# A change to a kernel

A Trainium2 kernel in raw Bass. Each change is traced through the code before it is run; then its result is given, and at the end why.

## The inputs

From the reference program:

~~~python
D_MODEL = 1024
BATCH = 1
SEQ = 256
DEPTH = 2
MOBA_HEADS = 8
HEAD_DIM = 64
MOBA_BLOCK = 256
MOBA_TOPK = 3
MOBA_Q_CHUNK = 16
MLA_HEADS = 8
MLA_Q_LORA = 384
MLA_KV_LORA = 256
MLA_NOPE = 64
MLA_ROPE = 32
MLA_V = 64
ROPE_THETA = 10000.0
DIFF_HEADS = 4
DIFF_QK = 64
DIFF_V = 2 * DIFF_QK
PLE_DIM = 256
Q_BLOCK = 128
NORM_EPS = 1e-5
NEG = -1e30
MOBA_W = MOBA_HEADS * HEAD_DIM
MLA_W = MLA_HEADS * MLA_V
DIFF_W = DIFF_HEADS * DIFF_V
DIFF_QK_W = DIFF_HEADS * 2 * DIFF_QK
IN_SIZES = (MOBA_W, MOBA_W, MOBA_W, MOBA_W,
            MLA_Q_LORA, MLA_KV_LORA, MLA_ROPE, MLA_W,
            DIFF_QK_W, DIFF_QK_W, DIFF_W, DIFF_W)
IN_WIDTH = sum(IN_SIZES)
N_BRANCH = 3
ALPHA = (2 * DEPTH) ** 0.25
BETA = (8 * DEPTH) ** -0.25
D_MIX = D_MODEL
GROUP_DIM = 64
W_A = D_MIX // 4
W_SSD = D_MIX // 2
W_CONF = D_MIX - W_A - W_SSD
A_CONV = 3
SSD_HEAD_DIM = 64
SSD_HEADS = W_SSD // SSD_HEAD_DIM
SSD_GROUPS = 2
SSD_STATE = 128
SSD_CONV = 4
SSD_CHUNK = 128
CONF_KERNEL = 31
def setup_inputs(seed=0):
    out = dict(first_inputs(seed))
    for name, value in second_inputs(seed + 1).items():
        if name != "x":
            out[name + "_2"] = value
    return out
def setup_inputs(seed=0):
    import zlib
    import numpy as np
    out = dict(_drawn_inputs(seed))
    spreads = {}
    factors = {'mla_q_norm_g': 8.0,
     'mla_kv_norm_g': 8.0,
     'diff_lambda': 2.862,
     'diff_subln_g': 8.0,
     'b_merge': 8.0,
     'conf_ln_g_2': 4.339,
     'conf_ln_b_2': 5.741,
     'norm_final_2': 8.107,
     'conv_ssd_b_2': 3.349,
     'ssd_norm_w_2': 3.432,
     'norm_ffn_2': 2.703}
    for name, (base, spread) in spreads.items():
        noise = np.random.default_rng([zlib.crc32(name.encode()), seed]).standard_normal(out[name].shape)
        drawn = base * np.exp(spread * noise) if base else spread * noise
        out[name] = __import__('jax').numpy.asarray(drawn.astype(out[name].dtype))
    for name, factor in factors.items():
        out[name] = (out[name] * factor).astype(out[name].dtype)
    return out
~~~

## The kernel

This version passes the check below. Parts that the changes do not touch are left out, as marked.

~~~python
from contextlib import ExitStack
import numpy as np
import concourse.bass as bass
from concourse import mybir
F32 = mybir.dt.float32
ACT = mybir.ActivationFunctionType
ALU = mybir.AluOpType
AX = mybir.AxisListType
P = 128
S = 256
TT = S // P
D = 1024
DT = D // P
LAYERS = 2
HEADS = 8
HD = 64
ROPE = 32
MLA_D = HD + ROPE
# ... lines 19 to 26 left out
RING = 3
# ... lines 28 to 31 left out
BANKS = 4
# ... lines 33 to 40 left out
C_IDENT, C_DIST, C_MASK, C_TRI, C_MASKT, C_ROT, C_COS, C_SIN, C_LAM, C_DESC, C_IOTA, C_END = (
# ... lines 42 to 81 left out
    def __init__(self, handle, per=0):
        self.h, self.per = handle, per
    def at(self, turn, n):
        return turn * self.per + n
class Groups:
# ... lines 87 to 92 left out
    def index(self, name):
        return self.names.index(name)
    def nth(self, g):
        return sum(o == self.owner[g] for o in self.owner[:g + 1])
    def count(self, owner):
        return sum(o == owner for o in self.owner)
    def wait_full(self, eng, turn, name):
        eng.wait_ge(self.full.h, self.full.at(turn, self.index(name) + 1))
        return self.index(name) % self.banks
    def wait_drained(self, eng, turn, name):
        g = self.index(name)
        s = self.drained[self.owner[g]]
        eng.wait_ge(s.h, s.at(turn, self.nth(g)))
    def wait_bank(self, eng, turn, name):
        g = self.index(name)
        if g >= self.banks:
            self.wait_drained(eng, turn, self.names[g - self.banks])
# ... lines 110 to 138 stand in the diff
    + [("w_out", c, 256, 8) for c in range(0, 1024, 256)]
    + [("w_pg", c, 256, 8) for c in range(0, 1024, 256)])
assert len(UNITS1) % RING == 0
SPLIT1 = ([f"{h}{x}{n}" for h in "ad" for x in "qkv" for n in range(2)] + ["mc0", "mc1"]
# ... lines 143 to 146 left out
SPLIT_AT = [u for u, kind in enumerate(KINDS1) if kind == "split"]
# ... lines 148 to 157 left out
def build_kernel(nc, a, out):
    ctx = ExitStack()
    with ctx:
        def sb(name, shape, stack=ctx):
            return stack.enter_context(nc.sbuf_tensor(name, shape, F32))
        def sb_r(name, shape, stack=ctx):
            return stack.enter_context(nc.sbuf_tensor(name, shape, mybir.dt.float32r))
        def sem(name):
            return ctx.enter_context(nc.semaphore(name))
        def signal(name, per=0):
            return Signal(sem(name), per)
        bank = [ctx.enter_context(nc.psum_tensor(f"bank{i}", [P, 512], F32)) for i in range(8)]
# ... lines 170 to 175 left out
        cst = sb("cst", [P, C_END])
        xT = sb("xT", [P, DT, S])
        m0 = ExitStack()
        xh = sb_r("x_high", [P, DT, S], m0)
# ... lines 180 to 186 stand in the diff
        m1 = ExitStack()
        aqk = sb("aqk", [P, 8, S], m1)
        dqk = sb("dqk", [P, 8, S], m1)
# ... lines 190 to 196 stand in the diff
        mv = sb("mv", [P, TT, 512], m1)
        rot = sb("rot", [P, 2, 512], m1)
        zs = sb("zs", [P, 12, S], m1)
        gates = sb("gates", [P, 8, S], m1)
        xl = sb_r("x_low", [P, DT, S], m1)
# ... lines 202 to 208 stand in the diff
        psum_ = sb("sums", [P, 8], m1)
        pinv = sb("pinv", [P, 8], m1)
        lam_p = sb("lam_p", [P, 2, HD], m1)
# ... lines 212 to 219 stand in the diff
        cat = sb("cat", [P, DT, S], m2)
        rs2 = sb("rs2", [P, 4, S], m2)
# ... lines 222 to 267 left out
        landed = [signal(f"w_landed{i}", 16 * len(UNITS1) // RING) for i in range(RING)]
# ... lines 269 to 272 left out
        hi_done, lo_done = (signal(n, 2 * len(SPLIT1)) for n in ("w_high_done", "w_low_done"))
        used = signal("split_half_used", len(SPLIT1))
# ... lines 275 to 283 stand in the diff
        par_in = signal("params_landed", 16)
        full = signal("group_full", sum(n not in STEPS for n, _ in ORDER1))
        dr_a = signal("drained_by_scalar", sum(o == "a" for _, o in ORDER1))
        dr_v = signal("drained_by_vector", sum(o == "v" for _, o in ORDER1))
        G1 = Groups([x for x in ORDER1 if x[0] not in STEPS], full, dr_a, dr_v)
# ... lines 289 to 292 left out
        z_tanh = signal("z_tanh", 6)
        ms_std, ms_done = (signal(n, 1) for n in ("latent_std", "latent_normed"))
        dn_sq, dn_std = (signal(n, 1) for n in ("diff_squares", "diff_std"))
# ... lines 296 to 300 left out
        mgd = signal("merged", 8)
        r_ready = signal("r_ready", 4)
        r2_ready = signal("r_gated", 4)
# ... lines 304 to 310 stand in the diff
            return (u + RING) % RING_E
        def expert_unit(u, cols, k):
            return ring_e[:, slot_e(u), 0:k * cols].rearrange("p (k n) -> p k n", n=cols)
        def views(b, n=2):
            return bank[b][:, :].rearrange("p (t s) -> p t s", t=n)
# ... lines 316 to 334 left out
        split_at2 = [u for u, kind in enumerate(kinds2) if kind == "split"]
# ... lines 336 to 351 left out
        out_full, out_done = signal("out_rows_ready"), sem("out_written")
        full2 = signal("group2_full", len(ORDER2))
        d2a = signal("drained2_by_scalar", sum(o == "a" for _, o in ORDER2))
        d2v = signal("drained2_by_vector", sum(o == "v" for _, o in ORDER2))
        G2 = Groups(ORDER2, full2, d2a, d2v, BANKS2)
        rt_full = signal("router_full")
        over_ready = signal("over_list_ready")
        def unit_used(eng, turn, m, s=0):
# ... lines 360 to 378 stand in the diff
                sp.dma_start(unit_view(u % RING, unit[3], unit[4]), source(*unit)).then_inc(
                    landed[u % RING].h, 16)
            def load(turn, e, m, name, half, step, s=0):
                rows = a[name][0]
                if name == "moe_w_down_2":
                    dram = rows[bass.ds(e, 1), bass.ds(step * 512 + half * S, S), :]
                    view = expert_unit(m, 1024, 2)
                else:
                    dram = rows[bass.ds(e, 1), half * 512:half * 512 + 512, bass.ds(step * 512, 512)]
# ... lines 388 to 433 left out
        sq_ready, std_ready = signal("norm_squares", 4), signal("norm_std", 1)
# ... lines 435 to 440 left out
        cf_sq, cf_std, cf_half, cf_t, cf_done = (signal(n, 1) for n in (
            "conf_squares", "conf_std", "conf_scaled", "conf_tanh", "conf_done"))
        yz_r, yz_sq, yz_std, yn_done, ac_done = (signal(n, k) for n, k in (
            ("yz_ready", 1), ("yz_squares", 1), ("yz_std", 1), ("yn_done", 1), ("branch_a_done", 1)))
        x_up = signal("x_updated")
        pad0, eps_set = sem("pads_cleared"), sem("eps_set")
# ... lines 447 to 460 left out
        nrm = {n: signal("norm_x_" + n) for n in ("sq", "full", "log", "std", "h")}
        fin_full = signal("result_full")
        @block.tensor
        def _(pe):
# ... lines 465 to 481 left out
            def split_project_first(b, slot, lo_at, x, count, wait_high, wait_low):
# ... lines 483 to 491 left out
                for kk in range(DT):
                    if kk % 2 == 0:
                        wait_low(kk // 2)
                    for t in range(2):
                        ins = mm(views(b)[:, t, :], wh[:, kk, t * P:(t + 1) * P], x[1][:, kk, :], False,
                                 kk == DT - 1, share=True)
                        if kk == DT - 1:
                            ins.then_inc((used if t == 0 else count).h, 1)
            def split_values(b, slot, lo_at, x, count):
                wh, wl = (w[:, slot, :].rearrange("p (k n) -> p k n", n=S) for w in (whi, wlo))
                pe.wait_ge(lo_done.h, lo_at + 1)
                for t in range(TT):
                    rows = slice(t * P, (t + 1) * P)
                    for kk in range(DT):
                        mm(views(b)[:, t, :], x[0][:, kk, rows], wh[:, kk, :], kk == 0, False)
# ... lines 507 to 513 stand in the diff
                for t in range(2):
                    for tt in range(TT):
                        ins = pe.transpose(views(b)[:, t, tt * P:(tt + 1) * P],
                                           xtok[:, tt, (2 * b + t) * P:(2 * b + t + 1) * P], ident)
                ins.then_inc(x0_full, 1)
            pe.wait_ge(ones_set, 6)
            def layer_body(layer):
# ... lines 521 to 527 left out
                def take(cols, k):
                    u = turn_to("plain")
                    s = landed[u % RING]
                    pe.wait_ge(s.h, s.at(layer, 16 * (u // RING + 1)))
                    return unit_view(u % RING, cols, k)
                def take_split(name):
                    turn_to("split")
                    q = splits[0]
                    splits[0] += 1
# ... lines 537 to 542 stand in the diff
                    for t in range(2):
# ... lines 544 to 608 left out
                for name, who in ORDER1:
# ... lines 610 to 634 left out
                    elif name == "pt":
                        w = take(256, 2)
                        b = begin(name)
                        for kk in range(2):
# ... lines 639 to 647 stand in the diff
                        if j == 0:
                            w = take(1024, 2)
                            G1.wait_drained(pe, layer, "pt")
                        project(name, w[:, :, 256 * j:256 * j + 256], peT, 2)
# ... lines 652 to 655 left out
                    elif name[:1] == "r":
                        if name == "rk":
                            G1.wait_drained(pe, layer, "mc2")
                            src, width = kr[0:MLA_D, :], S
# ... lines 660 to 704 left out
                    elif name in ("lm", "lv"):
                        b = begin(name)
                        owed[0] = w_free if name == "lm" else None
                        src, ready = (merged, r2_ready) if name == "lm" else (sq, ln_sq)
                        for kk in range(DT):
                            if kk % 2 == 0:
                                pe.wait_ge(ready.h, ready.at(layer, kk // 2 + 1))
                            ins = mm(views(b)[:, 0, :], ONES[D], src[:, kk, :], kk == 0, kk == DT - 1)
# ... lines 713 to 723 stand in the diff
                return w_free if u and kinds2[u - 1] == "plain" else None
# ... lines 725 to 730 left out
            def take(cols, k):
                u = turn_to("plain")
                unit_wait(pe, first_units + u)
# ... lines 734 to 1069 left out
        def _(act):
            def fn(dst, src, func, **kw):
                return nc.scalar.activation(dst, src, func, **kw)
            def copy(dst, src, scale=1.0):
                return nc.scalar.activation(dst, src, ACT.Copy, scale=scale)
            def split(slot, landed_at, q_slot, free, halves=(0, 1)):
                act.wait_ge(landed[slot].h, landed_at)
                for t in halves:
# ... lines 1078 to 1102 stand in the diff
                        fn(sc[:, m, 0:S], sc[:, m, 0:S], ACT.Exp, bias=nmax[:, m:m + 1],
                           accum_out=psum_[:, m:m + 1])
                        ins = fn(sc[:, m, S:384], sc[:, m, S:384], ACT.Exp, bias=nmax[:, 4 + m:5 + m],
# ... lines 1106 to 1114 left out
                def take_y(n):
                    kind, b = BATCHES[n]
                    act.wait_ge(pv_full.h, pv_full.at(layer, n + 1))
                    t0 = {"moba": 0, "mla": 4, "diff": 8}[kind] + 2 * b
# ... lines 1119 to 1131 stand in the diff
                    b = G1.wait_full(act, layer, f"mg{j}")
                    if j >= 4:
                        G1.wait_drained(act, layer, f"b{'abc'[j // 4 - 1]}{j % 4}")
                    for t in range(2):
                        ins = fn(gates[:, 2 * (j % 4) + t, :], views(b)[:, t, :], ACT.Tanh, scale=0.5,
                                 bias=par2[:, 2 * j + t:2 * j + t + 1])
                    ins.then_inc(dr_a.h, 1)
# ... lines 1139 to 1213 stand in the diff
                take_turned(5)
# ... lines 1215 to 1217 left out
                after("mg3")
# ... lines 1219 to 1231 stand in the diff
                        act.wait_ge(centred.h, centred.at(layer, j + 1))
# ... lines 1233 to 1245 stand in the diff
            def split2(i, free, times=0, halves=(0, 1)):
                n = first_units + split_at2[i]
                split(n % RING, times + 16 * (n // RING + 1), i % 2, free, halves)
            def high2(m, name, halves=(0, 1)):
                i = m * (len(SPLIT2) + 2 * FD) + SPLIT2.index(name)
                before = SPLIT2[SPLIT2.index(name) - 2]
                def free(t):
                    if t == 0:
                        act.wait_ge(used.h, first_splits + i - 1)
# ... lines 1255 to 1257 left out
            def high_ffn(g, halves=(0, 1)):
                def free(t):
                    if g >= 2 and t == 0:
                        act.wait_ge(used.h, first_splits + len(SPLIT2) + g - 1)
                    elif g >= 2:
                        act.wait_ge(ff_full.h, g - 1)
                    elif t == 0:
                        act.wait_ge(used.h, first_splits + len(SPLIT2) + g - 1)
                    else:
                        G2.wait_full(act, 0, SPLIT2[len(SPLIT2) + g - 2])
                split2(len(SPLIT2) + g, free, halves=halves)
            def high_parts(k):
# ... lines 1270 to 1283 stand in the diff
                    elif j == 0:
# ... lines 1285 to 1291 stand in the diff
                fn(ta[:, 0], views(b), ACT.Tanh, scale=0.5).then_inc(d2a.h, 1)
                high2(m, "xb1")
                act.wait_ge(pad0, 3)
                def pad(j):
                    b = G2.wait_full(act, m, f"xb{j}")
                    copy(xp[:, 2 * j:2 * j + 2, SSD_TAPS - 1:], views(b)).then_inc(d2a.h, 1)
                def tanh_x(j):
                    act.wait_ge(xc_half.h, xc_half.at(m, j + 1))
                    fn(xth[:, 2 * j:2 * j + 2, :], xc[:, 2 * j:2 * j + 2, :], ACT.Tanh).then_inc(xc_t.h, 1)
# ... lines 1301 to 1339 left out
                def exps(j):
                    G2.wait_drained(act, m, f"acb{j}")
                    fn(em[:, 2 * j:2 * j + 2, :], em[:, 2 * j:2 * j + 2, :], ACT.Exp, scale=-1.0).then_inc(em_exp.h, 1)
# ... lines 1343 to 1348 left out
                tanh_z(1)
# ... lines 1350 to 1360 stand in the diff
                for j in range(4):
                    if n < 3:
                        G2.wait_drained(act, n - 1, f"wo{j}")
                    square(j).then_inc(nrm["sq"].h, 1)
# ... lines 1365 to 1371 stand in the diff
            high_ffn(1)
            def gate(step, half, b):
                act.wait_ge(ff_full.h, step)
                fn(ta[:, half], views(b), ACT.Tanh, scale=0.5).then_inc(ff_t.h, 1)
# ... lines 1376 to 1475 left out
        def _(dve):
# ... lines 1477 to 1479 left out
            def ts(dst, x, s1, s2=None, op0=ALU.mult, op1=None):
                if op1 is None:
                    return nc.vector.tensor_scalar(dst, x, s1, None, op0)
                return nc.vector.tensor_scalar(dst, x, s1, s2, op0, op1)
# ... lines 1484 to 1486 left out
            def link(ins):
                link_at[0] += 1
# ... lines 1489 to 1495 stand in the diff
                def softmax(n):
# ... lines 1497 to 1523 left out
                def silu2(name, i, k):
                    b = G1.wait_full(dve, layer, name)
                    dve.wait_ge(z_tanh.h, z_tanh.at(layer, k + 1))
                    stt(zs[:, 2 * k:2 * k + 2, :], tmp[:, i, :].rearrange("p (t s) -> p t s", t=2), 1.0,
                        views(b), ALU.add, ALU.mult).then_inc(dr_v.h, 1)
# ... lines 1529 to 1545 left out
                ts(par2[:, 0:24], par[:, P_BM:P_BM + 24], 0.5).then_inc(halfb.h, 1)
                ts(par2[:, 24:25], par[:, P_SUB:P_SUB + 1], par[:, P_LAM + 1:P_LAM + 2])
                lv = par[:, P_LQK:P1_END].rearrange("p (a b d) -> p a b d", b=2, d=HD)
# ... lines 1549 to 1552 left out
                link(tt_(lam[:, 2:3], lam[:, 3:4], par[:, P_LAM:P_LAM + 1], ALU.subtract))
                softmax(0)
                drain("dk0", dqk[:, 4:6, :])
# ... lines 1556 to 1569 stand in the diff
                    n = 1 if name == "rk" else 2
                    r = slice(HD, MLA_D)
# ... lines 1572 to 1575 left out
                    tt_(turned, got, table(C_SIN), ALU.mult).then_inc(dr_v.h, 1)
# ... lines 1577 to 1579 left out
                rope("rk", kr[HD:MLA_D, :].unsqueeze(1), 0).then_inc(kroped.h, 1)
                for j in range(4):
                    rope(f"rq{j}", qb[HD:MLA_D, 2 * j:2 * j + 2, :], j + 1).then_inc(rope_q.h, 1)
# ... lines 1583 to 1589 stand in the diff
                gate(0)
                softmax(4)
                silu2("bz0", 0, 2)
                silu2("bz1", 1, 3)
# ... lines 1594 to 1604 stand in the diff
                dve.wait_ge(y_ready.h, y_ready.at(layer, 6))
                gate(1)
                for c, br in enumerate("abc"):
                    for j in range(4):
# ... lines 1609 to 1611 left out
                        dst = merged[:, 2 * j:2 * j + 2, :]
# ... lines 1613 to 1625 left out
                for j in range(4):
# ... lines 1627 to 1629 left out
                    stt(merged[:, 2 * j:2 * j + 2, :], u, 0.5, r1[:, 2 * j:2 * j + 2, :], ALU.mult, ALU.add).then_inc(
                        r2_ready.h, 1)
                b = G1.wait_full(dve, layer, "lm")
                for j in range(4):
# ... lines 1634 to 1651 stand in the diff
                tt_(hl[:, pair, :], h[:, pair, :], hh[:, pair, :].bitcast(F32), ALU.subtract).then_inc(
                    hl_ready.h, 1)
            def low2(i, t):
                n = first_units + split_at2[i]
                dve.wait_ge(hi_done.h, 2 * (first_splits + i) + t + 1)
                tt_(half_of(wlo[:, i % 2, :], t), half_of(ring[:, n % RING, :], t),
                    half_of(whi[:, i % 2, :], t).bitcast(F32), ALU.subtract).then_inc(lo_done.h, 1)
            def mixer(m):
                def drain(name):
                    return G2.wait_full(dve, m, name)
                def low(name, halves=(0, 1)):
                    for t in halves:
                        low2(m * (len(SPLIT2) + 2 * FD) + SPLIT2.index(name), t)
# ... lines 1665 to 1879 left out
            def low(turn, m, s=0):
                dve.wait_ge(eh_done.h, turn * UNITS_E + s * 6 + (m + 1))
                tt_(ewl[:, m % SPLITS_E, :], ring_e[:, slot_e(m), :], ewh[:, m % SPLITS_E, :].bitcast(F32),
                    ALU.subtract).then_inc(el_done.h, 1)
# ... lines 1884 to 2030 left out
            for n in range(4):
                dve.wait_ge(fin_full.h, n + 1)
# ... lines 2033 to 2039 stand in the diff
            nc.gpsimd.memset(ones[:, 3], 1.0 / P).then_inc(ones_set, 1)
            nc.gpsimd.memset(zeros[:, 0:256], 0.0).then_inc(w_free.h, RING)
            nc.gpsimd.memset(kr[0:HD, :], 0.0).then_inc(ones_set, 1)
            nc.gpsimd.memset(zeros[:, 256:512], 0.0).then_inc(ones_set, 1)
            def low(slot, q_slot, hi_at):
                for t in range(2):
                    pool.wait_ge(hi_done.h, hi_at + t)
# ... lines 2047 to 2061 stand in the diff
            for m in range(LAYERS):
                if m == 0:
                    pool.wait_ge(x_ready.h, b1_end)
# ... lines 2065 to 2116 left out
~~~

## The check

Each version is built for the chip and then run in the instruction-level simulator with its race detector on. The run must end, and the outputs must be finite and agree with the reference within bounds. A version can fail by a data race, a semaphore race, a deadlock, NaN or inf, wrong values, a read of memory that it has not written, or a refusal by the build. The simulator fills memory that was never written with NaN and refuses most reads of bytes that still belong to an earlier tile.

## Change 1, to the kernel above

~~~diff
--- before.py
+++ after.py
@@ -110,29 +110,30 @@
         return g % self.banks
 BATCHES = [("moba", 0), ("moba", 1), ("diff", 0), ("diff", 1), ("mla", 0), ("mla", 1)]
 ORDER1 = [
+    ("pt", "a"), ("pl0", "a"), ("pl1", "a"), ("pl2", "a"), ("pl3", "a"),
     ("aq0", "a"), ("aq1", "a"), ("ak0", "v"), ("ak1", "v"), ("av0", "a"), ("av1", "a"), ("A", 0),
-    ("dq0", "a"), ("dq1", "a"), ("B", 0), ("dk0", "v"), ("dk1", "v"), ("V", 0), ("A", 1),
-    ("dv0", "a"), ("dv1", "a"), ("B", 1), ("mc0", "a"), ("mc1", "a"), ("V", 1), ("A", 2),
-    ("mc2", "a"), ("pt", "a"), ("pl0", "a"), ("pl1", "a"), ("ms", "v"), ("B", 2), ("pl2", "a"),
-    ("pl3", "a"), ("V", 2), ("A", 3), ("uq0", "a"), ("uq1", "a"), ("uq2", "a"), ("uq3", "a"),
+    ("dq0", "a"), ("dq1", "a"), ("dk0", "v"), ("B", 0), ("dk1", "v"), ("V", 0), ("A", 1),
+    ("dv0", "a"), ("dv1", "a"), ("B", 1), ("mc0", "a"), ("V", 1), ("A", 2),
+    ("mc1", "a"), ("mc2", "a"), ("ms", "a"), ("B", 2), ("az0", "v"), ("V", 2), ("A", 3),
+    ("uq0", "a"), ("uq1", "a"), ("uq2", "a"), ("uq3", "a"),
     ("rk", "v"), ("rq0", "v"), ("rq1", "v"), ("kn0", "a"), ("kn1", "a"), ("kn2", "a"),
     ("kn3", "a"), ("rq2", "v"), ("rq3", "v"), ("mv0", "v"), ("mv1", "v"), ("B", 3),
-    ("az0", "v"), ("az1", "v"), ("V", 3), ("A", 4), ("bz0", "v"), ("bz1", "v"), ("B", 4),
-    ("cz0", "v"), ("cz1", "v"), ("V", 4), ("A", 5), ("dn0", "v"), ("dn1", "v"),
+    ("az1", "v"), ("V", 3), ("A", 4), ("bz0", "v"), ("bz1", "v"), ("B", 4),
+    ("cz0", "v"), ("cz1", "v"), ("V", 4), ("A", 5), ("dn0", "a"), ("dn1", "a"),
     ("mg0", "a"), ("mg1", "a"), ("B", 5), ("mg2", "a"), ("mg3", "a"), ("V", 5),
 ] + [(f"ba{j}", "v") for j in range(4)] + [
     x for c, br in ((1, "b"), (2, "c"))
     for x in [(f"mg{4 * c + j}", "a") for j in range(4)] + [(f"b{br}{j}", "v") for j in range(4)]] + [
     (f"ou{j}", "a") for j in range(4)] + [(f"pg{j}", "a") for j in range(4)] + [
-    ("lm", "v"), ("lv", "v")]
+    ("lm", "v"), ("lv", "a")]
 STEPS = ("A", "B", "V")
 UNITS1 = (
-    [("w_in", c, 256, 8) for c in range(0, 1536, 256)]
+    [("p", 0, 256, 2), ("w_ple", 0, 1024, 2)]
+    + [("w_in", c, 256, 8) for c in range(0, 1536, 256)]
     + [("w_in", c, 256, 8) for c in range(3232, 3232 + 1536, 256)]
-    + [("w_in", 2048, 256, 8), ("w_in", 2304, 256, 8), ("w_in", 2560, 160, 8)]
-    + [("p", 0, 256, 2), ("w_ple", 0, 1024, 2)]
+    + [("w_in", 2048, 256, 8), ("w_in", 2304, 256, 8), ("w_in", 2560, 160, 8), ("w_in", 1536, 256, 8)]
     + [("w_uq", c, 192, 3) for c in range(0, 768, 192)] + [("w_ukv", 0, 1024, 2)]
-    + [("w_in", c, 256, 8) for c in (1536, 1792, 2720, 2976, 4768, 5024)]
+    + [("w_in", c, 256, 8) for c in (1792, 2720, 2976, 4768, 5024)]
     + [x for n, w in enumerate(("w_a", "w_b", "w_c"))
        for x in [("w_merge", 1024 * n + c, 256, 8) for c in range(0, 1024, 256)]
        + [(w, c, 512, 4) for c in (0, 512)]]
@@ -180,7 +181,7 @@
         m0.close()
         sq = sb("sq", [P, DT, S])
         ones = sb("ones", [P, 4, P])
-        eps = sb("eps", [P, 1])
+        eps = sb("eps", [P, 2])
         zeros = ctx.enter_context(nc.sbuf_tensor("zeros", [P, 512], mybir.dt.bfloat16))
         ident = cst[:, C_IDENT:C_IDENT + P]
         ONES = {D: ones[:, 0], Q_LORA: ones[:, 1], KV_LORA: ones[:, 2], P: ones[:, 3]}
@@ -190,7 +191,6 @@
         av = sb("av", [P, TT, 512], m1)
         dv = sb("dv", [P, TT, 512], m1)
         cq = sb("cq", [P, 5, S], m1)
-        cn = sb("cn", [P, 5, S], m1)
         kr = sb("kr", [P, S], m1)
         qb = sb("qb", [P, HEADS, S], m1)
         kb = sb("kb", [P, HEADS, S], m1)
@@ -202,7 +202,7 @@
         y = sb("y", [P, 12, S], m1)
         sc = sb("sc", [P, 4, 384], m1)
         pT = sb("pT", [P, 4, 384], m1)
-        peT = sb("peT", [P, 2, S], m1)
+        pleT = sb("pleT", [P, DT, S], m1)
         tmp = sb("tmp", [P, 2, 512], m1)
         rstd = sb("rstd", [P, 4, S], m1)
         nmax = sb("nmax", [P, 8], m1)
@@ -212,8 +212,9 @@
         lam = sb("lam", [P, 4], m1)
         par = sb("par", [P, P1_END], m1)
         par2 = sb("par2", [P, 32], m1)
-        pleT, merged = aqk, dqk
+        cn, merged = cq, dqk
         r1, ou = qb, kb
+        peT = sc[:, :, :].rearrange("p m c -> p (m c)")[:, 0:2 * S].rearrange("p (k s) -> p k s", s=S)
         m1.close()
         m2 = ExitStack()
         h = sb("h", [P, DT, S], m2)
@@ -275,9 +276,15 @@
         xh_ready, xl_ready = signal("x_high_ready", 4), signal("x_low_ready", 4)
         h_part, hh_ready, hl_ready = (signal(n, 4) for n in ("h_tiles_ready", "h_high_ready", "h_low_ready"))
         first_units = len(UNITS1) * LAYERS
+        def split_unit(layer, q):
+            if q < len(SPLIT1):
+                return layer * len(UNITS1) + SPLIT_AT[q]
+            if layer + 1 < LAYERS:
+                return (layer + 1) * len(UNITS1) + SPLIT_AT[q - len(SPLIT1)]
+            return first_units + split_at2[q - len(SPLIT1)]
         def unit_wait(eng, n):
             eng.wait_ge(landed[n % RING].h, 16 * (n // RING + 1))
-        cst_in, x_in = sem("constants_landed"), sem("x_landed")
+        ident_in, cst_in, x_in = sem("identity_landed"), sem("constants_landed"), sem("x_landed")
         ones_set = sem("ones_set")
         x0_full = sem("x_transposed")
         x_ready = signal("x_ready", DT)
@@ -304,7 +311,7 @@
         ln_sq, ln_std, normed = (signal(n, k) for n, k in (
             ("ln_squares", 4), ("ln_std", 1), ("ln_scaled", DT)))
         centred = signal("ln_centred", 3)
-        vlink = signal("vector_step", 34)
+        vlink = signal("vector_step")
         def unit_view(slot, cols, k):
             return ring[:, slot, 0:k * cols].rearrange("p (k n) -> p k n", n=cols)
         def slot_e(u):
@@ -360,19 +367,20 @@
             eng.wait_ge(e_used.h, turn * UNITS_E + s * 6 + (m + 1))
         @block.sync
         def _(sp):
-            sp.dma_start(cst[:, :], a["cst"]).then_inc(cst_in, 16)
+            sp.dma_start(cst[:, 0:P], a["cst"][:, 0:P]).then_inc(ident_in, 16)
             sp.dma_start(sq[:, :, :].rearrange("p (t a) s -> p t (a s)", t=TT),
                          a["x"][0].rearrange("(t p) d -> p t d", p=P)).then_inc(x_in, 16)
-            with sp.Fori(0, LAYERS) as layer:
+            for layer in range(LAYERS):
                 for u, (name, c0, cols, k) in enumerate(UNITS1):
                     s, n = slot_freed(KINDS1, u) if u >= RING else (w_free, u + 1)
                     sp.wait_ge(s.h, s.at(layer, n))
                     src = {"p": "p", "w_a": "w_branch_a", "w_b": "w_branch_b", "w_c": "w_branch_c",
                            "w_pg": "w_ple_gate", "w_uq": "mla_w_uq", "w_ukv": "mla_w_ukv"}.get(name, name)
-                    dram = a[src][bass.ds(layer, 1), 0:k * P, c0:c0 + cols] if name != "p" else \
-                        a["p"][bass.ds(layer, 1), 0, :, :]
-                    dram = dram.rearrange("o (k p) n -> p (o k) n", p=P)
-                    sp.dma_start(unit_view(u % RING, cols, k), dram).then_inc(landed[u % RING].h, 16)
+                    dram = a[src][layer, 0:k * P, c0:c0 + cols] if name != "p" else a["p"][layer, 0, :, :]
+                    sp.dma_start(unit_view(u % RING, cols, k), dram.rearrange("(k p) n -> p k n", p=P)).then_inc(
+                        landed[u % RING].h, 16)
+                    if layer == 0 and u == RING - 1:
+                        sp.dma_start(cst[:, P:], a["cst"][:, P:]).then_inc(cst_in, 16)
             for u, unit in enumerate(units2):
                 s, n = slot_freed(kinds2, u) if u >= RING else (w_free, u + 1)
                 sp.wait_ge(s.h, s.at(LAYERS, n))
@@ -507,7 +515,7 @@
                         mm(views(b)[:, t, :], x[1][:, kk, rows], wh[:, kk, :], False, False)
                         ins = mm(views(b)[:, t, :], x[0][:, kk, rows], wl[:, kk, :], False, kk == DT - 1)
                     ins.then_inc((used if t == 0 else count).h, 1)
-            pe.wait_ge(cst_in, 16)
+            pe.wait_ge(ident_in, 16)
             pe.wait_ge(x_in, 16)
             xtok = sq[:, :, :].rearrange("p (t a) s -> p t (a s)", t=TT)
             for b in range(4):
@@ -537,6 +545,9 @@
                     assert SPLIT1[q] == name
                     return q % 2, lo_done.at(layer, 2 * q + 1), (xh, xl), full
                 def begin(name):
+                    g = G1.index(name)
+                    if g < BANKS and layer:
+                        G1.wait_drained(pe, layer - 1, [n for i, n in enumerate(G1.names) if i % BANKS == g][-1])
                     return G1.wait_bank(pe, layer, name)
                 def project(name, w, x, k, m=P, wait_x=None):
                     b = begin(name)
@@ -639,9 +650,6 @@
                             for t in range(TT):
                                 ins = pe.transpose(views(b)[:, kk, t * P:(t + 1) * P],
                                                    w[:, t, kk * P:(kk + 1) * P], ident)
-                                if kk + t == 0:
-                                    ins.then_inc(owed[0].h, 1)
-                        owed[0] = None
                         ins.then_inc(full.h, 1)
                     elif name[:2] == "pl":
                         j = int(name[2])
@@ -713,11 +721,13 @@
                         ins.then_inc(full.h, 1)
                     else:
                         if name == "aq0":
+                            if layer == 0:
+                                pe.wait_ge(cst_in, 16)
                             split_project_first(begin(name), *take_split(name), wait_x_high, wait_x_low)
                         else:
                             split_project(begin(name), *take_split(name))
                 assert unit[0] == len(UNITS1)
-            with pe.Fori(0, LAYERS) as layer:
+            for layer in range(LAYERS):
                 layer_body(layer)
             unit, splits = [0], [0]
             def owed_by(u):
@@ -1078,25 +1088,40 @@
                     if free:
                         free(t)
                     copy(half_of(whi[:, q_slot, :], t), half_of(ring[:, slot, :], t)).then_inc(hi_done.h, 1)
-            act.wait_ge(eps_set, 1)
+            act.wait_ge(eps_set, 2)
             def split1(layer, q):
-                u = SPLIT_AT[q] if q < len(SPLIT1) else len(UNITS1) + SPLIT_AT[q - len(SPLIT1)]
-                before = SPLIT1[q - 2]
+                n = split_unit(layer, q)
                 def free(t):
+                    if q >= 2:
+                        turn, before = layer, SPLIT1[q - 2]
+                    elif layer:
+                        turn, before = layer - 1, SPLIT1[q - 2]
+                    else:
+                        return
                     if t == 0 and before[1] != "v":
-                        act.wait_ge(used.h, used.at(layer, q - 1))
+                        act.wait_ge(used.h, layer * len(SPLIT1) + q - 1)
                     else:
-                        G1.wait_full(act, layer, before)
-                split(u % RING, landed[0].at(layer, 16 * (u // RING + 1)), q % 2, free)
-            for q in range(2):
-                split(SPLIT_AT[q], 16, q, None)
+                        G1.wait_full(act, turn, before)
+                split(n % RING, 16 * (n // RING + 1), q % 2, free)
+            def drain(layer, name, dst, scale=1.0, rows=slice(0, P)):
+                b = G1.wait_full(act, layer, name)
+                copy(dst, views(b)[rows], scale).then_inc(dr_a.h, 1)
+            def drain_ple(layer, j):
+                drain(layer, f"pl{j}", pleT[:, 2 * j:2 * j + 2, :])
+            def inv_std(dst, src, e, log, at_log):
+                fn(dst, src, ACT.Ln, bias=eps[:, e:e + 1]).then_inc(log, 1)
+                act.wait_ge(log, at_log)
+                return fn(dst, dst, ACT.Exp, scale=-0.5)
+            def drained_at(layer, name):
+                return dr_a.at(layer, G1.nth(G1.index(name)))
             for b in range(4):
                 act.wait_ge(x0_full, b + 1)
                 copy(xT[:, 2 * b:2 * b + 2, :], views(b)).then_inc(x_ready.h, 2)
+            drain(0, "pt", peT)
+            split1(0, 0)
+            for j in range(4):
+                drain_ple(0, j)
             def layer_body(layer):
-                def drain(name, dst, scale=1.0, rows=slice(0, P)):
-                    b = G1.wait_full(act, layer, name)
-                    copy(dst, views(b)[rows], scale).then_inc(dr_a.h, 1)
                 def exps(n):
                     act.wait_ge(sc_max.h, sc_max.at(layer, n + 1))
                     for m in range(4):
@@ -1119,13 +1144,11 @@
                     copy(y[:, t0:t0 + 2, :], views(7)).then_inc(y_ready.h, 1)
                 def after(name):
                     split1(layer, SPLIT1.index(name) + 2)
-                def gate_tanh(names, first):
-                    for i, name in enumerate(names):
-                        b = G1.wait_full(act, layer, name)
-                        if first + i >= 2:
-                            G1.wait_drained(act, layer, ["az0", "az1", "bz0", "bz1", "cz0", "cz1"][first + i - 2])
-                        fn(tmp[:, i, :], bank[b][:, :], ACT.Tanh, scale=0.5).then_inc(z_tanh.h, 1)
-                        after(name)
+                def gate_tanh(name, k):
+                    b = G1.wait_full(act, layer, name)
+                    if k >= 2:
+                        G1.wait_drained(act, layer, ["az0", "az1", "bz0", "bz1", "cz0", "cz1"][k - 2])
+                    fn(tmp[:, k % 2, :], bank[b][:, :], ACT.Tanh, scale=0.5).then_inc(z_tanh.h, 1)
                 def merge_gate(j):
                     if j not in (3, 7, 10, 11):
                         after(f"mg{j}")
@@ -1139,75 +1162,83 @@
                     if j == 7:
                         after("mg7")
                 scale = HD ** -0.5
+                split1(layer, 1)
                 after("aq0")
-                drain("aq0", aqk[:, 0:2, :], scale)
+                drain(layer, "aq0", aqk[:, 0:2, :], scale)
                 after("aq1")
-                drain("aq1", aqk[:, 2:4, :], scale)
+                drain(layer, "aq1", aqk[:, 2:4, :], scale)
                 after("ak0")
                 after("ak1")
                 after("av0")
-                drain("av0", av[:, :, 0:S])
+                drain(layer, "av0", av[:, :, 0:S])
                 after("av1")
-                drain("av1", av[:, :, S:512])
+                drain(layer, "av1", av[:, :, S:512])
                 act.wait_ge(lamp.h, lamp.at(layer, 1))
                 fn(lam[:, 0:2], lam[:, 0:2], ACT.Exp).then_inc(lame.h, 1)
                 exps(0)
                 after("dq0")
-                drain("dq0", dqk[:, 0:2, :], scale)
+                drain(layer, "dq0", dqk[:, 0:2, :], scale)
                 after("dq1")
-                drain("dq1", dqk[:, 2:4, :], scale)
+                drain(layer, "dq1", dqk[:, 2:4, :], scale)
+                after("dk0")
                 take_turned(0)
-                after("dk0")
                 after("dk1")
                 take_y(0)
                 exps(1)
                 after("dv0")
-                drain("dv0", dv[:, :, 0:S])
+                drain(layer, "dv0", dv[:, :, 0:S])
                 after("dv1")
-                drain("dv1", dv[:, :, S:512])
+                drain(layer, "dv1", dv[:, :, S:512])
                 take_turned(1)
-                for i, name in enumerate(("mc0", "mc1")):
-                    b = G1.wait_full(act, layer, name)
+                def latent(i):
+                    b = G1.wait_full(act, layer, f"mc{i}")
                     copy(cq[:, 2 * i:2 * i + 2, :], views(b))
                     fn(gates[:, 2 * i:2 * i + 2, :], views(b), ACT.Square).then_inc(dr_a.h, 1)
+                after("mc0")
+                latent(0)
                 take_y(1)
                 exps(2)
+                latent(1)
                 b = G1.wait_full(act, layer, "mc2")
                 copy(cq[:, 4, :], views(b)[:, 0, :])
                 fn(gates[:, 4, :], views(b)[:, 0, :], ACT.Square)
                 copy(kr[HD:MLA_D, :], views(b)[HD:MLA_D, 1, :]).then_inc(dr_a.h, 1)
-                drain("pt", peT[:, :, :])
-                for j in range(2):
-                    drain(f"pl{j}", pleT[:, 2 * j:2 * j + 2, :])
-                G1.wait_drained(act, layer, "ms")
-                fn(rstd[:, 0:2, :], rstd[:, 0:2, :], ACT.Sqrt).then_inc(ms_std.h, 1)
+                b = G1.wait_full(act, layer, "ms")
+                inv_std(rstd[:, 0:2, :], views(b), 1, dr_a.h, drained_at(layer, "ms")).then_inc(ms_std.h, 1)
                 take_turned(2)
-                for j in range(2, 4):
-                    drain(f"pl{j}", pleT[:, 2 * j:2 * j + 2, :])
+                gate_tanh("az0", 0)
                 take_y(2)
                 exps(3)
                 for j in range(4):
-                    drain(f"uq{j}", qb[0:MLA_D, 2 * j:2 * j + 2, :], MLA_D ** -0.5, slice(0, MLA_D))
+                    drain(layer, f"uq{j}", qb[0:MLA_D, 2 * j:2 * j + 2, :], MLA_D ** -0.5, slice(0, MLA_D))
                 for j in range(4):
-                    drain(f"kn{j}", kb[0:HD, 2 * j:2 * j + 2, :], 1.0, slice(0, HD))
-                    if j % 2:
-                        after(f"mc{j // 2}")
+                    drain(layer, f"kn{j}", kb[0:HD, 2 * j:2 * j + 2, :], 1.0, slice(0, HD))
+                after("mc1")
+                after("az0")
                 act.wait_ge(kroped.h, kroped.at(layer, 1))
                 copy(kb[HD:MLA_D, :, :], kr[HD:MLA_D, :].unsqueeze(1).broadcast_to([ROPE, HEADS, S])).then_inc(
                     kall.h, 1)
                 take_turned(3)
-                gate_tanh(("az0", "az1"), 0)
+                gate_tanh("az1", 1)
+                after("az1")
                 take_y(3)
                 act.wait_ge(y_ready.h, y_ready.at(layer, 4))
                 fn(gates[:, 0:4, :], y[:, 8:12, :], ACT.Square).then_inc(dn_sq.h, 1)
                 exps(4)
-                gate_tanh(("bz0", "bz1"), 2)
+                for n in range(2):
+                    gate_tanh(f"bz{n}", 2 + n)
+                    after(f"bz{n}")
                 take_turned(4)
-                gate_tanh(("cz0", "cz1"), 4)
+                for n in range(2):
+                    gate_tanh(f"cz{n}", 4 + n)
+                    after(f"cz{n}")
                 take_y(4)
                 exps(5)
+                for n in range(2):
+                    b = G1.wait_full(act, layer, f"dn{n}")
+                    fn(rstd[:, 2 * n:2 * n + 2, :], views(b), ACT.Ln, bias=eps[:, 0:1]).then_inc(dr_a.h, 1)
                 G1.wait_drained(act, layer, "dn1")
-                fn(rstd[:, :, :], rstd[:, :, :], ACT.Sqrt).then_inc(dn_std.h, 1)
+                fn(rstd[:, :, :], rstd[:, :, :], ACT.Exp, scale=-0.5).then_inc(dn_std.h, 1)
                 act.wait_ge(halfb.h, halfb.at(layer, 1))
                 merge_gate(0)
                 merge_gate(1)
@@ -1219,13 +1250,13 @@
                 for j in range(4, 12):
                     merge_gate(j)
                 for j in range(4):
-                    drain(f"ou{j}", ou[:, 2 * j:2 * j + 2, :], 0.5)
+                    drain(layer, f"ou{j}", ou[:, 2 * j:2 * j + 2, :], 0.5)
                 for j in range(4):
                     b = G1.wait_full(act, layer, f"pg{j}")
                     if j >= 2:
                         act.wait_ge(r2_ready.h, r2_ready.at(layer, j - 1))
                     fn(tmp[:, j % 2, :], bank[b][:, :], ACT.Tanh, scale=0.5).then_inc(dr_a.h, 1)
-                    if j >= 2:
+                    if j == 2 or (j == 3 and layer == LAYERS - 1):
                         after(f"mg{8 + j}")
                 for j in range(4):
                     if j < 3:
@@ -1233,13 +1264,21 @@
                     else:
                         G1.wait_drained(act, layer, "lm")
                     fn(sq[:, 2 * j:2 * j + 2, :], r1[:, 2 * j:2 * j + 2, :], ACT.Square).then_inc(ln_sq.h, 1)
-                G1.wait_drained(act, layer, "lv")
-                fn(rstd[:, 0, :], rstd[:, 0, :], ACT.Sqrt).then_inc(ln_std.h, 1)
+                b = G1.wait_full(act, layer, "lv")
+                inv_std(rstd[:, 0, :], views(b)[:, 0, :], 0, dr_a.h, drained_at(layer, "lv")).then_inc(ln_std.h, 1)
+                ahead = layer + 1 < LAYERS
+                if ahead:
+                    drain(layer + 1, "pt", peT)
                 for t in range(DT):
                     act.wait_ge(normed.h, normed.at(layer, t + 1))
                     fn(xT[:, t, :], r1[:, t, :], ACT.Identity, bias=par[:, P_LB + t:P_LB + t + 1]).then_inc(
                         x_ready.h, 1)
-            with act.Fori(0, LAYERS) as layer:
+                    if ahead and t == 3:
+                        drain_ple(layer + 1, 0)
+                if ahead:
+                    for j in range(1, 4):
+                        drain_ple(layer + 1, j)
+            for layer in range(LAYERS):
                 layer_body(layer)
             def square(j):
                 return fn(sq[:, 2 * j:2 * j + 2, :], xT[:, 2 * j:2 * j + 2, :], ACT.Square)
@@ -1270,14 +1309,9 @@
                 for n in range(4):
                     act.wait_ge(h_part.h, h_part.at(k, n + 1))
                     copy(hh[:, 2 * n:2 * n + 2, :], h[:, 2 * n:2 * n + 2, :]).then_inc(hh_ready.h, 1)
-            def inv_std(dst, src, signal_log, at_log):
-                fn(dst, src, ACT.Ln, bias=eps[:, 0:1]).then_inc(signal_log, 1)
-                act.wait_ge(signal_log, at_log)
-                return fn(dst, dst, ACT.Exp, scale=-0.5)
             def mixer(m):
-                def drained_at(name):
-                    g = G2.index(name)
-                    return d2a.at(m, G2.nth(g))
+                def drained2_at(name):
+                    return d2a.at(m, G2.nth(G2.index(name)))
                 for j in range(4):
                     if m:
                         act.wait_ge(x_up.h, j + 1)
@@ -1285,7 +1319,7 @@
                         act.wait_ge(x_ready.h, b1_end)
                     square(j).then_inc(sq_ready.h, 1)
                 b = G2.wait_full(act, m, "ms")
-                inv_std(rs2[:, 0, :], views(b)[:, 0, :], d2a.h, drained_at("ms")).then_inc(std_ready.h, 1)
+                inv_std(rs2[:, 0, :], views(b)[:, 0, :], 0, d2a.h, drained2_at("ms")).then_inc(std_ready.h, 1)
                 high_parts(2 * m)
                 high2(m, "xb0")
                 b = G2.wait_full(act, m, "gg")
@@ -1350,11 +1384,11 @@
                 act.wait_ge(yz_r.h, yz_r.at(m, 1))
                 fn(sq[:, 0:4, :], cat[:, 2:6, :], ACT.Square).then_inc(yz_sq.h, 1)
                 b = G2.wait_full(act, m, "gn")
-                inv_std(rs2[:, 2:4, :], views(b), d2a.h, drained_at("gn")).then_inc(yz_std.h, 1)
+                inv_std(rs2[:, 2:4, :], views(b), 0, d2a.h, drained2_at("gn")).then_inc(yz_std.h, 1)
                 G2.wait_drained(act, m, "cm")
                 fn(sq[:, 4:6, :], gc[:, :, :], ACT.Square).then_inc(cf_sq.h, 1)
                 b = G2.wait_full(act, m, "cv")
-                inv_std(rs2[:, 1, :], views(b)[:, 0, :], d2a.h, drained_at("cv")).then_inc(cf_std.h, 1)
+                inv_std(rs2[:, 1, :], views(b)[:, 0, :], 0, d2a.h, drained2_at("cv")).then_inc(cf_std.h, 1)
                 act.wait_ge(cf_half.h, cf_half.at(m, 1))
                 fn(yt[:, :, :], gc[:, :, :], ACT.Tanh).then_inc(cf_t.h, 1)
             def norm(n):
@@ -1365,7 +1399,7 @@
                 if n == 1:
                     high_ffn(0)
                 act.wait_ge(nrm["full"].h, n)
-                inv_std(rs2[:, 0, :], views(0)[:, 0, :], nrm["log"].h, n).then_inc(nrm["std"].h, 1)
+                inv_std(rs2[:, 0, :], views(0)[:, 0, :], 0, nrm["log"].h, n).then_inc(nrm["std"].h, 1)
             mixer(0)
             norm(1)
             high_parts(1)
@@ -1489,7 +1523,6 @@
                 ins.then_inc(vlink.h, 1)
                 dve.wait_ge(vlink.h, vlink.at(turn[0], link_at[0]))
             def layer_body(layer):
-                turn[0] = layer
                 def drain(name, dst):
                     b = G1.wait_full(dve, layer, name)
                     nc.vector.tensor_copy(dst, views(b)).then_inc(dr_v.h, 1)
@@ -1556,14 +1589,12 @@
                 drain("dk1", dqk[:, 6:8, :])
                 softmax(1)
                 softmax(2)
-                b = G1.wait_full(dve, layer, "ms")
-                ts(rstd[:, 0:2, :], views(b), 1e-6, None, ALU.add).then_inc(dr_v.h, 1)
                 dve.wait_ge(ms_std.h, ms_std.at(layer, 1))
-                link(nc.vector.reciprocal(rstd[:, 0:2, :], rstd[:, 0:2, :]))
                 for t in range(5):
                     ins = stt(cn[:, t, :], cq[:, t, :], par[:, P_GQ + t:P_GQ + t + 1], rstd[:, int(t >= 3), :],
                               ALU.mult, ALU.mult)
                 ins.then_inc(ms_done.h, 1)
+                silu2("az0", 0, 0)
                 softmax(3)
                 def rope(name, dst, j):
                     b = G1.wait_full(dve, layer, name)
@@ -1583,7 +1614,6 @@
                 for t in range(TT):
                     b = G1.wait_full(dve, layer, f"mv{t}")
                     nc.vector.tensor_copy(mv[:, t, :], bank[b][:, :]).then_inc(dr_v.h, 1)
-                silu2("az0", 0, 0)
                 silu2("az1", 1, 1)
                 dve.wait_ge(y_ready.h, y_ready.at(layer, 2))
                 G1.wait_drained(dve, layer, "az1")
@@ -1594,11 +1624,7 @@
                 silu2("cz0", 0, 4)
                 silu2("cz1", 1, 5)
                 softmax(5)
-                for j in range(2):
-                    b = G1.wait_full(dve, layer, f"dn{j}")
-                    ts(rstd[:, 2 * j:2 * j + 2, :], views(b), 1e-5, None, ALU.add).then_inc(dr_v.h, 1)
                 dve.wait_ge(dn_std.h, dn_std.at(layer, 1))
-                link(nc.vector.reciprocal(rstd[:, :, :], rstd[:, :, :]))
                 link(stt(y[:, 8:12, :], y[:, 8:12, :], par2[:, 24:25], rstd[:, :, :], ALU.mult, ALU.mult))
                 G1.wait_drained(dve, layer, "cz1")
                 gate(2)
@@ -1634,18 +1660,12 @@
                     pair = slice(2 * j, 2 * j + 2)
                     tt_(r1[:, pair, :], merged[:, pair, :], views(b)[:, 0:1, :].broadcast_to([P, 2, S]),
                         ALU.subtract).then_inc((centred if j < 3 else dr_v).h, 1)
-                b = G1.wait_full(dve, layer, "lv")
-                ts(rstd[:, 0, :], views(b)[:, 0, :], 1e-5, None, ALU.add).then_inc(dr_v.h, 1)
                 dve.wait_ge(ln_std.h, ln_std.at(layer, 1))
-                link(nc.vector.reciprocal(rstd[:, 0, :], rstd[:, 0, :]))
                 for t in range(DT):
                     stt(r1[:, t, :], r1[:, t, :], par[:, P_LG + t:P_LG + t + 1], rstd[:, 0, :],
                         ALU.mult, ALU.mult).then_inc(normed.h, 1)
-            dve.wait_ge(x0_full, 4)
-            with dve.Fori(0, LAYERS) as layer:
+            for layer in range(LAYERS):
                 layer_body(layer)
-            assert link_at[0] == vlink.per, f"vector steps of a layer: {link_at[0]}"
-            turn[0], link_at[0] = LAYERS, 0
             def low_part(k, n):
                 dve.wait_ge(hh_ready.h, hh_ready.at(k, n + 1))
                 pair = slice(2 * n, 2 * n + 2)
@@ -2033,7 +2053,8 @@
                 nc.vector.tensor_copy(h[:, 2 * n:2 * n + 2, :], views(n)).then_inc(out_full.h, 1)
         @block.gpsimd
         def _(pool):
-            nc.gpsimd.memset(eps[:, :], 1e-5).then_inc(eps_set, 1)
+            nc.gpsimd.memset(eps[:, 0:1], 1e-5).then_inc(eps_set, 1)
+            nc.gpsimd.memset(eps[:, 1:2], 1e-6).then_inc(eps_set, 1)
             nc.gpsimd.memset(ones[:, 0], 1.0 / D).then_inc(ones_set, 1)
             nc.gpsimd.memset(ones[:, 1], 1.0 / Q_LORA).then_inc(ones_set, 1)
             nc.gpsimd.memset(ones[:, 2], 1.0 / KV_LORA).then_inc(ones_set, 1)
@@ -2047,15 +2068,14 @@
                     nc.gpsimd.tensor_tensor(half_of(wlo[:, q_slot, :], t), half_of(ring[:, slot, :], t),
                                             half_of(whi[:, q_slot, :], t).bitcast(F32), ALU.subtract).then_inc(
                         lo_done.h, 1)
-            for q in range(2):
-                low(SPLIT_AT[q], q, 2 * q + 1)
-            with pool.Fori(0, LAYERS) as layer:
+            def low1(layer, q):
+                low(split_unit(layer, q) % RING, q % 2, 2 * (layer * len(SPLIT1) + q) + 1)
+            low1(0, 0)
+            for layer in range(LAYERS):
                 pool.wait_ge(x_ready.h, x_ready.at(layer, DT))
-                pool.dma_start(par[:, :], a["params1"][bass.ds(layer, 1), :, :].rearrange("o p c -> (o p) c")).then_inc(
-                    par_in.h, 16)
-                for q in range(2, len(SPLIT1) + 2):
-                    u = SPLIT_AT[q] if q < len(SPLIT1) else len(UNITS1) + SPLIT_AT[q - len(SPLIT1)]
-                    low(u % RING, q % 2, hi_done.at(layer, 2 * q + 1))
+                pool.dma_start(par[:, :], a["params1"][layer, :, :]).then_inc(par_in.h, 16)
+                for q in range(1, len(SPLIT1) + (1 if layer + 1 < LAYERS else 2)):
+                    low1(layer, q)
             def low2(i, times=0):
                 n = first_units + split_at2[i]
                 low(n % RING, i % 2, times + (2 * (first_splits + i) + 1))
~~~

### Trace

1. The diff, hunk by hunk.
- ORDER1/UNITS1: `pt`, `pl0..3` now lead the layer; `az0` moves to between `ms` and `uq0`; `ms`, `dn`, `lv` become ScalarE-drained; units `p`, `w_ple` take slots 0 and 1.
- `eps` has two columns; `cn` aliases `cq`; `peT` aliases `sc`; `pleT` has its own 8 KiB.
- `split_unit`, `ident_in` and a late `cst[:, P:]` load are added; `vlink` has per 0; the loops are unrolled.
- PE: waits `ident_in` instead of `cst_in` before the first transposes; `begin` gains a cross-layer bank wait; `pt` no longer releases a unit; `cst_in` is awaited at `aq0`.
- ScalarE: `split1` rewritten, `inv_std` replaces Sqrt plus reciprocal, pt/pl drains moved ahead, next layer's drains at the tail.
- VectorE: the add, reciprocal and `x0_full` steps go. GpSimd: two eps memsets and `low1`.

2. Drain order against ORDER1. ScalarE-owned names run pt, pl0-3, aq0, aq1, av0, av1, dq0, dq1, dv0, dv1, mc0, mc1, mc2, ms, uq, kn, dn0, dn1, mg, ou, pg, lv. The ScalarE program increments `dr_a` in that order, with `latent(1)` before mc2 and `inv_std` supplying ms and lv. VectorE runs ak, dk, az0, rk, rq, mv, az1, bz, cz, which also matches. Counts close.

3. Does `az0` stall anything? Names run mc0, mc1, mc2, ms, az0, uq0..3, so with 4 banks az0 waits for mc0 and uq3 waits for az0. `gate_tanh("az0", 0)` follows `take_turned(2)`, whose step B2 precedes az0 on PE; `silu2("az0", 0, 0)` follows the cn loop, fed by `ms_std`. No wait points backwards.

4. Unit release. The lm branch sets `owed[0]` and then calls only `mm`, so `mm` carries the release. In pl0, `take` owes unit `p` and the first `mm` frees it; `w_ple` is freed by the first `mm` of `aq0`. `pt` has no unit before it in its layer, and the last pg unit goes out at `lm`, so the deleted `owed[0].h` increment is not missed.

5. Splitting ahead across the layers. At j == 2 of the pg loop, ScalarE waits for layer 1's unit 2, which needs slot 2 from the last `w_pg`. That is freed at lm's first matmul, which needs pg0 drained and `r2_ready` 1. Both precede j == 2 on their chains, since VectorE makes `r2_ready` 1 from pg0's tanh and pg3's bank waits only for ou3. `split1(1, 1)` then waits for `used` >= len(SPLIT1), the whole previous layer. GpSimd's ranges cover q = 1..len, and up to len+1 in the last layer, with q = 0 done ahead. No cycle appears.

6. `cn, merged = cq, dqk`: `stt(cn[:, t, :], cq[:, t, :], ...)` reads and writes the same elements in place. Its `cq` input was finished before `ms`, and PE reads after `ms_done`. The next layer's cq write waits for that layer's `mc0` full, after PE's earlier matmuls. Harmless.

7. `peT` over `sc`: in layer 0 the first scores come from step A, after pl3 on PE. TensorE matmuls complete in program order, so a softmax write to `sc` that follows A's result comes after the `peT` reads. In layer 1 `drain(layer + 1, "pt", peT)` follows the last `take_turned(5)`. `pleT` for layer 1 is written after `normed` 4, past the gating that precedes `r2_ready`. The lines forming `u` are left out, so its operands stay unchecked.

8. Normalisers: `inv_std` has PSUM in, SBUF out and a [P,1] bias, legal on ScalarE; Ln then Exp at -0.5 gives the inverse root. Column 1 holds 1e-6 and `eps_set` 2 covers both memsets. The Ln to Exp read waits on `dr_a`. `vlink` now counts on through one running `link_at`, with per 0. The declared sizes grow by 6144 − 5120 + 4 bytes per partition; no total can be formed.

9. Bank ownership at the very start. Is bank 0 free when `pt` writes it? PE writes x transposes with `pe.transpose(views(b)[:, t, ...]...)` for b = 0..3, banks 0 to 3, each batch raising `x0_full`. ScalarE then runs `act.wait_ge(x0_full, b + 1)` and `copy(xT[...], views(b)).then_inc(x_ready.h, 2)`: the readers of banks 0..3.
PE goes on with `pe.wait_ge(ones_set, 6)`, enters layer 0 and takes `pt`: `w = take(256, 2)`, `b = begin(name)`, then transposes into `views(b)[:, kk, ...]`. G1.index("pt") = 0, bank 0.

10. Waits met by PE before that write. `take` waits for `landed[0]` >= 16: raised by the DMA of `p`, which waits only for `w_free` >= 1 from a GpSimd memset. `ones_set` comes from memsets. In `begin`, `g < BANKS and layer` is false at layer 0, and `wait_bank` has `if g >= self.banks`, false for 0. None depends on ScalarE's copy of bank 0. `x_in` and `ident_in` are loads.
Previously bank 0's first group was `aq0`, whose `split_project_first` is given `wait_x_high`; x_high derives from xT, so that wait carried the drain. `pt` takes nothing from xT, so moving it first drops the protection.

11. The other banks: pl0 goes to bank 1 after `G1.wait_drained(pe, layer, "pt")`. ScalarE drains pt after all four x copies, so pl0, pl1, pl2 (banks 1 to 3) are ordered, and pl3 waits for pt. Only `pt` on bank 0 is exposed. In layer 1 the new `begin` wait covers it.

12. Consequence: PE's transposes into bank 0 and ScalarE's `copy(xT[:, 0:2, :], views(0))` are unordered. The Trainium skill's PSUM page says a TensorE write and a ScalarE read on one bank and quadrant must be semaphore-guarded, and the hardware does not arbitrate. `p` landing late makes overlap less likely in time but orders nothing. The lines between `def layer_body` and `take`, and those before the group loop, are left out; a wait on `x_ready` there would close this, but none is printed.

13. Weighing: the release, split-ahead, alias and count questions close. The one open access is met first, in layer 0 at start-up: `pt` writing bank 0 over the untaken x transposes. It should be reported as a data race on PSUM; values could be right by timing, yet nothing printed orders the pair.

Verdict before the run: it fails with a data race (chance of passing: 23 in 100).

### Result

The version failed with a data race.

~~~text
PsumBankConflict: PSUM bank conflict (core 0): Activation READ(bank0) and the earlier PE WRITE(bank0) both use PSUM bank 0, partitions 0-31, and nothing orders them: the earlier instruction is PE instruction #20 and engine Activation is only synchronized with PE instructions through #4.
Prior Instruction I-844 :  PE Matmult out=[dt.float32@bank0_set+384:[[512, 128], [1, 128]]] in=[dt.float32@cst_set:[[1900, 128], [1, 128]], dt.float32@ring_set+384:[[6144, 128], [1, 128]]] start_tensor_calc=True stop_tensor_calc=True is_transpose=True tile_size=(128, 128) tile_position=(0, 0)  update:S[group_full]++1
Current Instruction I-9447 : ACT Activation out=[dt.float32@xT_set:[[2048, 128], [1, 512]]] in=[dt.float32@bank0_set:[[512, 128], [1, 512]], 0, 1, 0] func=ActivationFunctionType.Copy  update:S[x_ready]+=2
~~~

## Trying a fix

Step 12 of the trace found this: I-844 is `pt`'s PE transpose into bank 0, I-9447 ScalarE's `copy(xT[:, 0:2, :], views(0))`. The repair makes layer 0's first writes wait for `x_ready`; `begin` serves all four banks.

~~~diff
--- before.py
+++ after.py
@@ -549,4 +549,6 @@
                     if g < BANKS and layer:
                         G1.wait_drained(pe, layer - 1, [n for i, n in enumerate(G1.names) if i % BANKS == g][-1])
+                    elif g < BANKS:
+                        pe.wait_ge(x_ready.h, 2 * g + 2)
                     return G1.wait_bank(pe, layer, name)
                 def project(name, w, x, k, m=P, wait_x=None):
~~~

The copy from bank g brings `x_ready` to 2g + 2, so each layer 0 opener follows its bank's reader. The copies need only `eps_set`, which comes from GpSimd's memsets, and `x0_full`, which TensorE raises earlier, so no cycle forms, and ScalarE's later increments follow the counted ones. No memory is added. The remaining risk is a hidden second fault, such as a VectorE use of the late constants now that its `x0_full` wait is gone, or an alias whose readers are left out. Chance of passing: 74 in 100.

The patched version failed with a data race.

~~~text
RaceCondition: Single-core race (core 0)
WRITE(x_high) without proper synchronization with prior op READ(sq) which is PE instruction #5, but this WRITE is only synchronized with PE instructions through #4.
Prior Instruction I-827 :  PE Matmult out=[dt.float32@bank1_set:[[512, 128], [1, 128]]] in=[dt.float32@cst_set:[[1900, 128], [1, 128]], dt.float32@sq_set+256:[[2048, 128], [1, 128]]] start_tensor_calc=True stop_tensor_calc=True is_transpose=True tile_size=(128, 128) tile_position=(0, 0) 
Current Instruction I-11435 : DVE TensorCopy wait:S[x_ready]>=2 out=[dt.float32r@x_high_set:[[2048, 128], [1, 512]]] in=[dt.float32@xT_set:[[2048, 128], [1, 512]]]  update:S[x_high_ready]++1
~~~

### A second try, on top of the first

The run shows the bank 0 race gone and a fault it hid. I-11435 is VectorE's write of `x_high` after `x_ready` >= 2, ordered only past TensorE #4. I-827, TensorE #5, is the first of bank 1's four transposes and still reads `sq` at offset 256. `m0.close()` stands before `sq`, so `sq` reuses the bytes of `x_high`: the first VectorE copy would overwrite token rows that batches 1 to 3 read. The change deleted `dve.wait_ge(x0_full, 4)`, which held VectorE behind all four batches. The repair supplies that order before layer 0's first `x_high` write; restoring the line does so once and leaves the other removals alone. No other printed write in VectorE's start-up shows this slip; its left-out lines are unchecked.

~~~diff
--- before.py
+++ after.py
@@ -1667,4 +1667,5 @@
                     stt(r1[:, t, :], r1[:, t, :], par[:, P_LG + t:P_LG + t + 1], rstd[:, 0, :],
                         ALU.mult, ALU.mult).then_inc(normed.h, 1)
+            dve.wait_ge(x0_full, 4)
             for layer in range(LAYERS):
                 layer_body(layer)
~~~

`x0_full` reaches 4 only at the last transpose of batch 3, after every `sq` read, so each `x_high` write follows them. TensorE raises it before any wait on VectorE, and nothing raises it further, so neither a cycle nor a semaphore race forms. The old wait also implied the whole constant load and now implies only the identity columns; printed uses come behind TensorE's `cst_in` wait. A further hidden fault in left-out lines remains the main risk. Chance of passing: 80 in 100.

The patched version passed the check.

The pass confirms that both races are gone; the first patched run did not by itself show this of bank 0, since it may have stopped before the write of `pt`. The patched version was not run on a chip. The restored wait cures the second fault but gives up the overlap of the first `x_high` copy with later transposes. In `begin`, only `pt` needed the new branch; step 11 had ordered banks 1 to 3. "batches 1 to 3 read" is false of the first copy: it covers columns 0 to 511, which batches 0 and 1 read.

## Why change 1 failed

The rule for the first fault is in the message and on the PSUM page of the Trainium skill: two engines on one bank and quadrant must be ordered. Before the change, `aq0` came first, and `wait_x_high` likely protected bank 0, since its data derives from xT; those lines are left out.

A chip could be harmed (not run): the page says the hardware does not arbitrate, and colliding reads mostly get wrong data. Without overlap, the copy could still read `pt` data into xT.

The second fault has the rule of reused SBUF bytes: a write must come after every read of what they held. An `x_ready` count stands for the batches that ScalarE has copied, not for those that TensorE has still to read. The token rows lie as 1024 columns for each half of the tokens, so VectorE's second copy, columns 512 to 1023, could overwrite what batches 2 and 3 read. `x0_full` at 4 stands for all of the reads.

The trace in hindsight. The forecast of a data race was right. Steps 9 and 10 decided it, and the first message settles the doubt left in step 12: no unprinted line orders the pair. Step 11 also holds. The analysis was incomplete: step 1 lists the removal of VectorE's `x0_full` wait, but no later step asks what it guarded, and step 13 calls the bank "the one open access", which the second run contradicts. A wait on `x_ready` alone, as step 12 proposes, leaves that second race open. Step 4 leaned on the left-out bodies of `mm` and `turn_to`, step 5 on the left-out rest of SPLIT1, and the protection named in step 10 on the left-out body of `wait_x_high`. The patched version's pass bears out in the simulator the aliases, counts and releases that steps 2 to 7 closed.

To carry over. When a group is moved to the front of a PSUM rotation whose first turn has no bank wait, list what start-up code left in that bank and check that the new first group waits for its reader. The old first group may have been protected only by its data dependency. When a wait is deleted, ask the same of every buffer that it guarded, including those that share bytes.
